# A change to a kernel

A Trainium2 kernel in raw Bass. Each change is traced through the code before it is run; then its result is given, and at the end why.

## The inputs

From the reference program:

~~~python
D_MODEL = 1024
BATCH = 1
SEQ = 256
DEPTH = 2
DEC_BATCH = 1
DEC_SEQ = 256
PAST_LEN = 128
GRID_W = 64
N_MIXERS = 2
N_RWKV = (DEPTH + 1) // 2
N_ATTN = DEPTH // 2
RW_HEAD = 64
RW_HEADS = D_MODEL // RW_HEAD
LORA_W = 64
LORA_A = 64
LORA_V = 32
LORA_G = 128
GN_EPS = 64e-5
AT_HEAD = 128
AT_QH = D_MODEL // AT_HEAD
AT_KVH = 2
AT_GROUP = AT_QH // AT_KVH
Q_BLOCK = 128
ROPE_THETA = 10000.0
D_FF = 2816
NORM_EPS = 1e-6
F32 = jnp.float32
kernel_name = 'hybrid_rwkv7_axial_gqa_encoder'
_drawn_inputs = setup_inputs
def setup_inputs(seed: int = 0) -> dict:
    key = jax.random.key(seed)
    ks = iter(jax.random.split(key, 48))
    D, F, H, N = D_MODEL, D_FF, RW_HEADS, RW_HEAD
    NR, NA = N_RWKV, N_ATTN
    def nrm(shape, scale):
        return jax.random.normal(next(ks), shape, F32) * scale
    def uni(shape, lo, hi):
        return jax.random.uniform(next(ks), shape, F32, lo, hi)
    qkv_w = (AT_QH + 2 * AT_KVH) * AT_HEAD
    return {
        'x_prompt': nrm((BATCH, SEQ, D), 1.0),
        'x_sample': nrm((DEC_BATCH, DEC_SEQ, D), 1.0),
        'c_prompt': nrm((BATCH, D), 1.0),
        'c_sample': nrm((DEC_BATCH, D), 1.0),
        'ada_w': nrm((DEPTH, D, 6 * D), 0.5 * D ** -0.5),
        'ada_b': nrm((DEPTH, 6 * D), 0.02),
        'norm_g': 1.0 + nrm((DEPTH, 4, D), 0.02),
        'rw_mu': uni((NR, 6, D), 0.0, 1.0),
        'rw_rkv': nrm((NR, 3, D, D), D ** -0.5),
        'rw_w0': uni((NR, 2, D), -6.0, -1.0),
        'rw_wA': nrm((NR, 2, D, LORA_W), D ** -0.5),
        'rw_wB': nrm((NR, 2, LORA_W, D), 0.1 * LORA_W ** -0.5),
        'rw_a0': nrm((NR, 2, D), 0.1),
        'rw_aA': nrm((NR, 2, D, LORA_A), D ** -0.5),
        'rw_aB': nrm((NR, 2, LORA_A, D), 0.1 * LORA_A ** -0.5),
        'rw_gA': nrm((NR, D, LORA_G), D ** -0.5),
        'rw_gB': nrm((NR, LORA_G, D), LORA_G ** -0.5),
        'rw_kk': 0.85 + nrm((NR, D), 0.02),
        'rw_ka': 1.0 + nrm((NR, D), 0.02),
        'rw_rk': nrm((NR, H, N), 0.1),
        'rw_lnx': jnp.stack([1.0 + nrm((NR, D), 0.02), nrm((NR, D), 0.02)], axis=1),
        'rw_o': nrm((NR, D, D), D ** -0.5),
        'rw_v0': nrm((NR - 1, D), 0.1),
        'rw_vA': nrm((NR - 1, D, LORA_V), D ** -0.5),
        'rw_vB': nrm((NR - 1, LORA_V, D), LORA_V ** -0.5),
        'at_qkv': nrm((NA, D, qkv_w), D ** -0.5),
        'at_qk_g': 1.0 + nrm((NA, 2, AT_HEAD), 0.02),
        'at_o': nrm((NA, D, D), D ** -0.5),
        'ffn_up': nrm((DEPTH, D, 2 * F), D ** -0.5),
        'ffn_conv_w': nrm((DEPTH, 3, F), 3 ** -0.5),
        'ffn_conv_b': nrm((DEPTH, F), 0.02),
        'ffn_down': nrm((DEPTH, F, D), F ** -0.5),
    }
def setup_inputs(seed=0):
    import zlib
    import numpy as np
    out = dict(_drawn_inputs(seed))
    spreads = {}
    factors = {'norm_g': 2.855,
     'rw_wA': 38.657,
     'rw_wB': 37.186,
     'rw_a0': 4.645,
     'rw_aA': 4.864,
     'rw_aB': 4.948,
     'rw_kk': 38.84,
     'rw_ka': 4.883,
     'at_qk_g': 8.0,
     'ffn_conv_b': 7.969}
    for name, (base, spread) in spreads.items():
        noise = np.random.default_rng([zlib.crc32(name.encode()), seed]).standard_normal(out[name].shape)
        drawn = base * np.exp(spread * noise) if base else spread * noise
        out[name] = __import__('jax').numpy.asarray(drawn.astype(out[name].dtype))
    for name, factor in factors.items():
        out[name] = (out[name] * factor).astype(out[name].dtype)
    return out
~~~

## The kernel

This version passes the check below. Parts that the changes do not touch are left out, as marked.

~~~python
from contextlib import ExitStack
import numpy as np
import concourse.bass as bass
from concourse import mybir
F32 = mybir.dt.float32
F32R = mybir.dt.float32r
ALU = mybir.AluOpType
ACT = mybir.ActivationFunctionType
AX_X = mybir.AxisListType.X
P = 128
D = 1024
KT = D // P
NSEQ = 2
SEQ = 256
TOK = NSEQ * SEQ
DEPTH = 2
# ... lines 17 to 19 left out
NDIR = 2
C = 64
NCH = TOK // C
# ... lines 23 to 30 left out
C_ADAB = 0
C_NORM = C_ADAB + DEPTH * 48
C_MU = C_NORM + DEPTH * 4 * KT
C_PAIR = C_MU + 6 * KT
NPP = 9
C_QKG = C_PAIR + KT * NPP
C_FFN = C_QKG + 2
NPARAM = C_FFN + DEPTH * FT * 4
K_ONES = 0
K_BLK = K_ONES + P
K_ID = K_BLK + P
K_GM = K_ID + P
K_NT = K_GM + NDIR * P
K_M1 = K_NT + NDIR * C
K_LV = K_M1 + NDIR * C
K_RES = K_LV + NDIR * LEVELS * C
K_COS = K_RES + TOK
K_SIN = K_COS + SEQ
K_EPS = K_SIN + SEQ
K_SEL = K_EPS + 2
K_EYE = K_SEL + NSEQ
NCONST = K_EYE + C
CG = 32
NCG = P // CG
def constants():
# ... lines 56 to 61 left out
    for n in range(NDIR):
        before = (i[:, None] < i[None, :]) if n == 0 else (i[:, None] > i[None, :])
# ... lines 64 to 68 left out
        t[:, K_M1 + n * C:K_M1 + (n + 1) * C] = np.tile((before.T & same(2)) | np.eye(C, dtype=bool), (2, 1))
# ... lines 70 to 79 left out
    t[:, K_COS:K_COS + SEQ] = np.tile(np.cos(ang).T, (2, 1))
# ... lines 81 to 87 left out
def encoder_trunk(nc, xT, cT, params, consts, ada_w, proj_w, lora_a, pair_w, gate_w, sel_w, rw_o, at_kv, at_q, at_o,
                  ffn_up, ffn_down, yT):
    ctx = ExitStack()
    ADA = 4
    ADA_PAIRS = KT - 2
    LATE_FIRST = ADA + ADA_PAIRS
    LATE_ROUNDS = (DEPTH * 6 * D // TOK - LATE_FIRST) // 2
    MC = TOK // P
    with ctx:
        sb = lambda name, shape: ctx.enter_context(nc.sbuf_tensor(name, shape, F32))
        sem = lambda name: ctx.enter_context(nc.semaphore(name))
        x_res = sb("x_res", [P, KT, TOK])
        pt = sb("pt", [P, NPARAM])
        ct = sb("ct", [P, NCONST])
        mod = sb("mod", [P, DEPTH * 6 * KT, NSEQ])
        gs = sb("gs", [P, KT, NSEQ])
        csil = sb("csil", [P, KT, CG])
        derived = sb("derived", [P, KT, 2])
        pcur = sb("pcur", [P, NPP + 2])
        fcur = sb("fcur", [P, 2, 4])
# ... lines 108 to 114 stand in the diff
        def view(*tensors):
            with ExitStack() as here:
                return [here.enter_context(nc.sbuf_tensor(name, shape, kind)) for name, shape, kind in tensors]
        h_pad, o_res, area = view(
            ("h_pad", [P, KT, NSEQ, SEQ + 2], F32),
            ("o_res", [P, KT, TOK], F32),
            ("area", [P, AREA], F32))
        h_lo_pad, h_hi, ff_hi, ff_lo, ffs, split_w, raw_w = view(
            ("h_lo_pad", [P, KT, NSEQ, SEQ + 2], F32R),
# ... lines 124 to 147 left out
        ps = ctx.enter_context(nc.psum_tensor("ps", [P, 8, 512], F32))
        k_all, r_all, v_all = (big[:, n * KT * TOK:(n + 1) * KT * TOK].rearrange("p (k t) -> p k t", k=KT) for n in range(3))
        projections = ((k_all, 2), (r_all, 0), (v_all, 3))
        mix_out = k_all
# ... lines 152 to 165 left out
        nt, mt, mc, xc = (part(1024).rearrange("p (n c s) -> p n c s", n=NDIR, c=NCH) for _ in range(4))
# ... lines 167 to 179 left out
        x0s = ring[:, 1, 6 * TOK:6 * TOK + 256].rearrange("p (n q i) -> p n q i", n=NDIR, q=NSEQ)
# ... lines 181 to 183 left out
        sq2 = (gm_flat[:, 0:TOK], gm_flat[:, TOK:2 * TOK])
        NTMP = 4
# ... lines 186 to 191 stand in the diff
        key_sq = tuple(area[:, BIG + 12 * 1024 + n * TOK:BIG + 12 * 1024 + (n + 1) * TOK] for n in range(4))
        x_mix = tuple(ring[:, 0, n * TOK:(n + 1) * TOK] for n in range(2))
        mix4 = tuple(ring[:, 0, n * TOK:(n + 1) * TOK] for n in range(2, 6))
        lora_w = ring[:, 1, 0:3 * D]
        arf = arn_odd
        h_lo = h_lo_pad[:, :, :, 1:SEQ + 1]
        att_hi = ff_hi[:, 0:KT, :]
        FU = NSEQ * (SEQ + 2)
        u_pad = tuple(ffs[:, n * FU:(n + 1) * FU].rearrange("p (q t) -> p q t", q=NSEQ) for n in range(2))
        conv = tuple(ffs[:, 2 * FU + n * TOK:2 * FU + (n + 1) * TOK] for n in range(2))
        out_sq = conv
        out_sum = sx[:, 0, :, :, :].rearrange("p n q i -> p (n q i)")
# ... lines 204 to 222 left out
        ones = ct[:, K_ONES:K_ONES + P]
        blk = ct[:, K_BLK:K_BLK + P]
        ident = ct[:, K_ID:K_ID + P]
        seqs = lambda ap: ap.rearrange("p (q t) -> p q t", q=NSEQ)
# ... lines 227 to 232 left out
        late_rows = tuple(sx[:, n, :, :, :].rearrange("p n q i -> p (n q i)") for n in range(2))
        chunks = lambda ap: ap.rearrange("p (c t) -> p c t", c=NCH)
# ... lines 235 to 241 stand in the diff
        all_done = sem("all_done")
# ... lines 243 to 249 stand in the diff
        proj_even, proj_odd = sem("proj_even"), sem("proj_odd")
        ada_row, ada_cols, ada_taken = sem("ada_row"), sem("ada_cols"), sem("ada_taken")
        late_in, late_done, late_row, late_cols, late_taken = (pair_of(n) for n in (
            "late_in", "late_done", "late_row", "late_cols", "late_taken"))
        sq_ready, sq_used = sem("sq_ready"), sem("sq_used")
# ... lines 255 to 260 stand in the diff
        piece_in = [sem(f"piece_in{r}") for r in range(NRAW)]
        w_hi, w_lo, w_used = sem("w_hi"), sem("w_lo"), sem("w_used")
        copied = sem("copied")
# ... lines 264 to 272 left out
        head_sum = sem("head_sum")
        kdf, kd_sum, bon_in = sem("kdf"), sem("kd_sum"), sem("bon_in")
# ... lines 275 to 281 stand in the diff
        x0_mm, x0_ev, u_mm, u_ev = (sem(n) for n in ("x0_mm", "x0_ev", "u_mm", "u_ev"))
        s_mm, s_ev, states_out = sem("s_mm"), sem("s_ev"), sem("states_out")
        y_mm, y_in = sem("y_mm"), sem("y_in")
        mean_mm, centred, dev_sq, var_mm, var_root = (sem(n) for n in (
# ... lines 286 to 292 stand in the diff
        a_tr, a_te, a_pv, a_o = sem("a_tr"), sem("a_te"), sem("a_pv"), sem("a_o")
# ... lines 294 to 302 left out
            def wait(self, n=None):
                if self.n:
                    self.eng.wait_ge(self.own, self.n if n is None else n)
# ... lines 306 to 330 left out
        def _(sp):
# ... lines 332 to 361 left out
            def mlp(l):
                def up(i, late=False):
                    for r in range(NRAW):
                        load(pieces_.n + NRAW * i + r, r, ffn_up[l, i, r], D)
                        if late and r >= 2:
                            sp.wait_ge(late_done[r - 2], i)
                            late_load(i, r - 2)
                if l == 0:
                    up(0)
                    sp.wait_ge(moving, 2 * KT)
# ... lines 372 to 381 left out
            sp.wait_ge(lora_mm, 1)
            def modulation_half(n):
                src = blocks(ada_w[ADA + n // 2])[:, :, n % 2 * 2 * P:(n % 2 + 1) * 2 * P]
                sp.dma_start(pair_blk, src).then_inc(pair_ada_in, 16)
            modulation_half(0)
            sp.dma_start(gbt[:], gate_w[0]).then_inc(gate_in, 16)
            for i in range(-2, KT):
                if i + 3 < KT:
                    sp.wait_ge(projected, 4 * (i + 3))
                    sp.dma_start(pair_cols, pair_w[i + 3]).then_inc(pair_in, 16)
                if i >= 1:
                    sp.wait_ge(gate_mm, i)
                    sp.dma_start(gbt[:], gate_w[i]).then_inc(gate_in, 16)
                for n in (2 * i, 2 * i + 1):
                    if 0 <= n < 2 * ADA_PAIRS - 1:
# ... lines 397 to 403 stand in the diff
                load(pieces_.n + m, m, at_kv[m], D)
            pieces_.add(2 * KVH)
            with sp.Fori(0, QH // 2) as i:
                for s in range(2):
                    load(pieces_.n + 2 * i + s, s, at_q[i, s], D, 2)
# ... lines 409 to 411 left out
            for k in range(0, KT, 2):
                sp.wait_ge(scaled_used, 7 * KT + k + 2)
                sp.dma_start(yT[:, k:k + 2], x_res[:, k:k + 2]).then_inc(stored, 16)
            sp.wait_ge(stored, 16 * KT // 2)
        @block.tensor
# ... lines 417 to 428 stand in the diff
                wh, wl = split_w[:, s, 0], split_w[:, s, 1]
                total = tiles if total is None else total
                for k in range(tiles):
                    if fresh:
                        pe.wait_ge(moving, moved[0] + k + 1)
                    o, t = k * P, first + k
                    mm(bank, wh[:, o:o + P], hi[:, t], start=(t == 0), stop=False)
                    mm(bank, wh[:, o:o + P], lo[:, t], start=False, stop=False)
                    last = mm(bank, wl[:, o:o + P], hi[:, t], start=False, stop=(t == total - 1))
                last.then_inc(w_used, 1)
            moved = [0]
            sums = [0]
# ... lines 441 to 447 stand in the diff
                        pe.wait_ge(copied, w.copies + 4 * i + m + 1)
# ... lines 449 to 451 left out
            def modulation(bank, blk):
                for k in range(KT):
                    g = k % NCG * CG
                    last = mm(bank[g:g + CG, :], csil[:, k, :], blk[:, k, :], start=(k < NCG), stop=(k >= KT - NCG))
                return last
            def mlp(l):
# ... lines 458 to 476 left out
                with pe.Fori(0, KT // 2) as i:
                    for s in range(2):
                        pe.wait_ge(copied, w.copies + 2 * i + s + 3)
# ... lines 480 to 487 left out
            def selected(out, rows):
                for m in range(TOK // P):
                    last = mm(out[:, 2 * m:2 * m + 2], rows[:, m * P:(m + 1) * P], ct[:, K_SEL:K_SEL + NSEQ],
                              start=True, stop=True)
                return last
            def ada(n):
                pe.wait_ge(ada_in[n], 16)
                modulation(ps[:, 1 + n, :], ada_blk[n]).then_inc(ada_done, 1)
                if n == 0:
                    pe.wait_ge(ct_in, 16)
# ... lines 498 to 504 stand in the diff
                pe.wait_ge(proj_odd if m % 2 else proj_even, j * KT // 2 + m // 2 + 1)
# ... lines 506 to 582 left out
            def group_mean(b):
# ... lines 584 to 586 left out
                mm(ps[:, 6, :], blk, o_res[:, b, :], start=True, stop=True).then_inc(mean_mm, 1)
# ... lines 588 to 594 left out
            def system(q):
                if q:
                    pe.wait_ge(tr_in, 5 * q)
# ... lines 598 to 604 left out
            def first_factors(q):
                pe.wait_ge(ident_in, q + 1)
                for c in range(NCH):
# ... lines 608 to 614 stand in the diff
                        swapped = mm(ps[a:b, 5, o], ident[lo:hi, lo:hi], xc[lo:hi, 1, c, :], start=True, stop=True)
                        last = mm(ps[lo:hi, 3, o], xc[lo:hi, 1, c, :], ident[lo:hi, lo:hi], start=True, stop=True)
# ... lines 617 to 650 left out
            def grams(q):
                for g in range(6):
                    bank = (4, 5, 2, 3)[g % 4]
# ... lines 654 to 670 left out
            def transposed(q, groups):
                for g in groups:
                    bank = (2, 3, 4, 5, 1)[g]
# ... lines 674 to 677 left out
                    for c in range(NCH):
                        for lo, hi in halves:
                            src = (kbn[q % 2][lo:hi, g // 2, c, (g % 2) * C:(g % 2 + 1) * C] if g < 4
# ... lines 681 to 698 left out
            def solved(p, j):
# ... lines 700 to 705 left out
                if j < CPS - 1:
                    for n, q in lanes:
                        c = chunk(n, q, j)
                        for lo, hi in halves:
                            o = ps[lo:hi, 0, 256 + (2 * n + q) * C:256 + (2 * n + q + 1) * C]
                            mm(o, kb[lo:hi, n, 0, c, :], vt[lo:hi, c, :], start=(n == q == 0), stop=False, skip_group_check=True)
                            if j > 0:
                                mm(o, ident[lo:hi, lo:hi], states[lo:hi, j, n, q, :], start=False, stop=False,
                                   skip_group_check=True)
                    from_values(p, j + 1)
            def next_state(p, j):
                pe.wait_ge(u_ev, CPS * p + j + 1)
                for n, q in lanes:
                    for lo, hi in halves:
                        last = mm(ps[lo:hi, 0, 256 + (2 * n + q) * C:256 + (2 * n + q + 1) * C],
                                  kb[lo:hi, n, 1, chunk(n, q, j), :], ut[lo:hi, j, n, q, :], start=False, stop=True,
                                  skip_group_check=True)
                last.then_inc(s_mm, 1)
            def outputs(p):
# ... lines 725 to 732 left out
                for n in range(NDIR):
                    for c in range(NCH):
                        for lo, hi in halves:
                            mm(ps[lo:hi, 0, c * C:(c + 1) * C], vt[lo:hi, c, :], gk[lo:hi, n, c, C:P], start=False, stop=False,
                               skip_group_check=True)
# ... lines 738 to 905 left out
            norm_sums()
# ... lines 907 to 909 left out
        def _(act):
            A = nc.scalar.activation
# ... lines 912 to 917 stand in the diff
                    if base + k >= 2:
                        act.wait_ge(sq_used, base + k - 1)
                    if norms[0]:
# ... lines 921 to 927 stand in the diff
                act.wait_ge(out_sq_added, outs[0] * KT + k + 1)
                A(out_sq[slot], bank, ACT.Square).then_inc(out_sq_in, 1)
# ... lines 930 to 936 stand in the diff
                for k in range(KT):
                    act.wait_ge(scaled, base + k + 1)
                    for q in range(NSEQ):
                        last = A(h_in[:, k, q, :], tmp4[k % NTMP][:, q * SEQ:(q + 1) * SEQ], ACT.Identity,
                                 scale=gs[:, k, q:q + 1], bias=mod[:, (6 * l + shift) * KT + k, q:q + 1])
                    last.then_inc(scaled_used, 1)
                    if split is not None and k % 2:
                        act.wait_ge(scaled_used, (norms[0] - 1) * KT + k + 1)
                        A(seqs(split[:, k, :]), h_in[:, k], ACT.Copy).then_inc(h_high_odd, 1)
# ... lines 946 to 948 left out
            def high(n, r, count, cols=D):
# ... lines 950 to 952 left out
                A(split_w[:, r % 2, 0, 0:cols], raw_w[:, r, 0:cols], ACT.Copy).then_inc(w_hi, 1)
            def high_input(finished, before):
                for k in range(KT):
                    act.wait_ge(finished, before + k + 1)
                    A(o_hi[:, k, :], o_res[:, k, :], ACT.Copy).then_inc(h_high, 1)
            def square():
# ... lines 959 to 965 stand in the diff
                def late_columns(i, s):
                    m = TOK // P
                    act.wait_ge(late_cols[s], i + 1)
                    A(mod[:, bass.ds(m * (LATE_FIRST + s) + 2 * m * i, m), :],
                      ps[:, 6 + s, 0:2 * m].rearrange("p (m q) -> p m q", m=m), ACT.Copy).then_inc(late_taken[s], 1)
                def up_round(i, cols, late=False):
                    for s in range(2):
# ... lines 973 to 979 left out
                        A(conv[s], ps[:, 2 * s, :], ACT.Identity, scale=fcur[:, s, 1:2],
                          bias=fcur[:, s, 3:4]).then_inc(u_ready, 1)
# ... lines 982 to 984 left out
                        for x in range(2):
                            if late and s == 0:
                                act.wait_ge(late_done[x], i + 1)
                                A(late_rows[x], ps[:, 6 + x, :], ACT.Copy).then_inc(late_row[x], 1)
                            elif late:
                                late_columns(i, x)
                def down_round(i, ahead):
                    for s in range(2):
                        for h in range(2):
                            n = w.n + NRAW * i + 2 * s + h
# ... lines 995 to 1001 stand in the diff
                if l == 0:
                    with act.Fori(0, LATE_ROUNDS) as i:
                        up_round(i, D, True)
                with act.Fori(LATE_ROUNDS if l == 0 else 0, FT // 2 - 1) as i:
# ... lines 1006 to 1012 stand in the diff
            act.wait_ge(c_in, 16)
            A(csil[:], csil[:], ACT.Silu).then_inc(c_ready, 1)
            def project_out(j):
                for m in range(0, KT, 2):
                    act.wait_ge(proj_mm, j * KT + m + 1)
                    A(projections[j][0][:, m, :], ps[:, m, :], ACT.Copy).then_inc(proj_even, 1)
            def columns_out(count, bank, first):
                act.wait_ge(ada_cols, count)
                A(mod[:, bass.ds(MC * first, MC), :], ps[:, bank, 0:2 * MC].rearrange("p (m q) -> p m q", m=MC),
                  ACT.Copy).then_inc(ada_taken, 1)
            def ada(n):
                act.wait_ge(ada_done, n + 1)
                A(ada_rows[n], ps[:, 1 + n, :], ACT.Copy).then_inc(ada_row, 1)
            ada(0)
            act.wait_ge(x_in, 16)
# ... lines 1028 to 1033 left out
            def affine(k):
                if k == 0:
                    act.wait_ge(gains_in, 1)
                act.wait_ge(scaled, k + 1)
                for q in range(NSEQ):
                    last = A(h_in[:, k, q, :], tmp4[k % NTMP][:, q * SEQ:(q + 1) * SEQ], ACT.Identity,
                             scale=gs[:, k, q:q + 1], bias=mod[:, k, q:q + 1])
                last.then_inc(scaled_used, 1)
# ... lines 1042 to 1057 left out
            for m in range(KT):
                if m >= 4:
                    act.wait_ge(key_sq_used, m - 3)
                A(key_sq[m % 4], k_all[:, m, :], ACT.Square,
                  scale=pt[:, C_PAIR + NPP * m + 4:C_PAIR + NPP * m + 5]).then_inc(key_sq_in, 1)
# ... lines 1063 to 1202 left out
            def root_of(n, s):
                act.wait_ge(a_ss, n + 1)
                A(q_root[s], ps[:, 2 + s, 0:8].rearrange("p (b x) -> p b x", x=2)[:, :, 0], ACT.Sqrt, scale=float(D // AH),
                  bias=ct[:, K_EPS:K_EPS + 1]).then_inc(a_rt, 1)
# ... lines 1207 to 1222 left out
            def heads(j, ahead):
                for s in range(2):
# ... lines 1225 to 1227 left out
                    for b in range(4):
                        last = A(prob[:, b, :], ps[:, 4 + b // 2, (b % 2) * SEQ:(b % 2 + 1) * SEQ], ACT.Exp,
                                 scale=q_scale[s][:, b:b + 1], bias=stat[:, 4 + b:5 + b], accum_out=stat[:, 8 + b:9 + b])
# ... lines 1231 to 1257 left out
        def _(dve):
            own = Own(dve, dve_own)
            V = nc.vector
            norms, posts, others = [0], [0], [0]
            def gains(l, norm, part_, pre):
                g = pt[:, C_NORM + (4 * l + norm) * KT:C_NORM + (4 * l + norm + 1) * KT].unsqueeze(2).broadcast_to([P, KT, NSEQ])
# ... lines 1264 to 1272 stand in the diff
                highs[odd] += 1
                dve.wait_ge(s, highs[odd])
                V.tensor_tensor(lo, src, hi.bitcast(F32), ALU.subtract).then_inc(moving, 1)
            def biases(lo, hi):
                b = pt[:, C_ADAB + lo:C_ADAB + hi].unsqueeze(2).broadcast_to([P, hi - lo, NSEQ])
                if hi <= LATE_FIRST * MC:
                    dve.wait_ge(ada_taken, hi // MC)
                else:
                    for s in range(2):
# ... lines 1282 to 1297 stand in the diff
                    for k in range(KT - 2, KT):
                        low_input(h_in[:, k], h_lo[:, k], seqs(hi[:, k, :]), k % 2)
                norms[0] += 1
            outs = [0]
            def add_output_squares():
                own.wait()
                own(V.memset(out_sum, 0.0))
                for k in range(KT):
                    dve.wait_ge(out_sq_in, outs[0] * KT + k + 1)
                    own.wait()
                    if k:
# ... lines 1309 to 1334 stand in the diff
                with dve.Fori(0, FT // 2) as i:
                    for s in range(2):
                        own.wait()
                        V.tensor_copy(fcur[:, s, :], pt[:, bass.ds(C_FFN + 4 * (l * FT + s) + 8 * i, 4)]).then_inc(fcols, 1)
                    for s in range(2):
                        dve.wait_ge(u_ready, l * FT + 2 * i + s + 1)
                        own.wait()
                        own(V.scalar_tensor_tensor(seqs(conv[s]), u_pad[s][:, :, 0:SEQ], fcur[:, s, 0:1], seqs(conv[s]),
# ... lines 1343 to 1359 left out
            dve.sem_inc(copied, NRAW)
# ... lines 1361 to 1365 left out
            dve.wait_ge(x_in, 16)
            pair_tab = pt[:, C_PAIR:C_PAIR + KT * NPP].rearrange("p (k n) -> p k n", n=NPP)
            own.wait()
            own(V.tensor_scalar(derived[:, :, 0:1], pair_tab[:, :, 4:5], -1.0, None, ALU.mult))
# ... lines 1370 to 1376 stand in the diff
                V.tensor_tensor(tmp4[k % NTMP], x_res[:, k, :], rs, ALU.mult).then_inc(scaled, 1)
            own.wait()
            for k in range(NTMP):
                normed(k)
            biases(0, ADA * MC)
            gains(0, 0, 1, True)
            own.wait()
            dve.sem_inc(gains_in, 1)
            norms[0] += 1
            mu = lambda n, k: pt[:, C_MU + n * KT + k:C_MU + n * KT + k + 1]
# ... lines 1387 to 1399 left out
            for k in range(KT):
                hk = h_pad[:, k]
                dve.wait_ge(scaled_used, k + 1)
# ... lines 1403 to 1511 left out
            def solution(p, j):
                dve.wait_ge(u_mm, CPS * p + j + 1)
                V.tensor_copy(ut[:, j], ps[:, 1, 0:256].rearrange("p (n q i) -> p n q i", n=NDIR, q=NSEQ)).then_inc(u_ev, 1)
            def state(p, j):
                dve.wait_ge(s_mm, (CPS - 1) * p + j + 1)
                V.tensor_tensor(states[:, j + 1], ps[:, 0, 256:512].rearrange("p (n q i) -> p n q i", n=NDIR, q=NSEQ),
                                pend[:, p % 2, :, :, j:j + 1].broadcast_to([P, NDIR, NSEQ, C]), ALU.mult).then_inc(s_ev, 1)
            def stage(i):
                p, q, r, b = i, i + 1, i + 2, i - 1
                scans, solves, prepares, norms_ = 0 <= p < KT, 0 <= q < KT, 1 <= r < KT, 0 <= b < KT
                if solves:
                    eight = lambda ap: ap.unsqueeze(1).broadcast_to([P, NCH, C])
                    dve.wait_ge(sys, 2 * q + 1)
                    V.tensor_tensor(nt[:, 0], chunks(ps[:, 2, :]), eight(ct[:, K_NT:K_NT + C]), ALU.mult).then_inc(sys_in, 1)
                    dve.wait_ge(sys, 2 * q + 2)
                    own(V.tensor_tensor(nt[:, 1], chunks(ps[:, 3, :]), eight(ct[:, K_NT + C:K_NT + 2 * C]), ALU.mult))
# ... lines 1528 to 1534 stand in the diff
                    pair_columns(r)
# ... lines 1536 to 1542 left out
                for l in range(LEVELS):
                    if solves:
                        for n in range(NDIR):
# ... lines 1546 to 1548 left out
                            V.tensor_tensor(xc[:, n, :, :], chunks(ps[:, 4 + n, :]), msk, ALU.mult).then_inc(xev[n], 1)
# ... lines 1550 to 1591 left out
                if solves:
                    for g in range(6):
                        dve.wait_ge(gram, 6 * q + g + 1)
                        n, x = (g // 2, g % 2) if g < 4 else (g - 4, 0)
                        bank = (4, 5, 2, 3)[g % 4]
# ... lines 1597 to 1600 left out
                        else:
                            msk = ct[:, K_GM + n * P + C:K_GM + (n + 1) * P].unsqueeze(1).broadcast_to([P, NCH, C])
                            V.tensor_tensor(gb[:, n, :, :], chunks(ps[:, bank, :]), msk, ALU.mult).then_inc(gram_in, 1)
# ... lines 1604 to 1608 left out
            products(0, 0)
            products(0, 1)
# ... lines 1611 to 1627 stand in the diff
                own.wait()
                own(V.tensor_tensor(seqs(swp[x])[0:C], seqs(raw[x])[C:P], sinb[C:P], ALU.mult))
# ... lines 1630 to 1641 left out
            def normalise(x, dst, n):
# ... lines 1643 to 1645 left out
                V.tensor_tensor(dst, rot[x], ars[x], ALU.mult).then_inc(a_q, 1)
# ... lines 1647 to 1652 left out
            def heads(j, ahead):
# ... lines 1654 to 1671 left out
                for s in range(2):
# ... lines 1673 to 1675 left out
                    V.tensor_copy(o_res[:, h, :], ps[:, s, :]).then_inc(a_o, 1)
                own.wait()
            own.loop_start()
            with dve.Fori(0, 2) as j:
                heads(j, True)
# ... lines 1681 to 1694 stand in the diff
            G = nc.gpsimd
            norms = [0]
            posts = [0]
            def u_pads():
                for s in range(2):
                    G.memset(u_pad[s][:, :, 0:1], 0.0)
                    G.memset(u_pad[s][:, :, SEQ + 1:SEQ + 2], 0.0)
            def high_input(hi):
                for k in range(0, KT, 2):
                    pool.wait_ge(scaled_used, norms[0] * KT + k + 1)
# ... lines 1705 to 1728 left out
            def post_norm(src):
                posts[0] += 1
                pool.wait_ge(rstd, posts[0])
                base = norms[0] * KT
                for k in range(KT):
                    if k in OWN_PRODUCTS:
                        continue
                    if base + k >= NTMP:
                        pool.wait_ge(scaled_used, base + k - NTMP + 1)
                    G.tensor_tensor(tmp4[k % NTMP], src[:, k, :], rs, ALU.mult).then_inc(out_scaled, 1)
                norms[0] += 1
            G.memset(h_pad[:, :, :, 0:1], 0.0)
            G.memset(h_pad[:, :, :, SEQ + 1:SEQ + 2], 0.0).then_inc(pads_in, 1)
            norms[0] += 1
            for n in range(3 * KT):
                pool.wait_ge(proj_hi, n + 1)
                G.tensor_tensor(split_p[:, n % 2, 1], raw_p[:, n % NRAW, :], split_p[:, n % 2, 0].bitcast(F32),
# ... lines 1746 to 1752 stand in the diff
                m1 = ct[:, K_M1:K_M1 + C].unsqueeze(1).broadcast_to([P, NCH, C])
                G.tensor_tensor(mt[:, 0], nt[:, 0], m1, ALU.mult).then_inc(ident_in, 1)
# ... lines 1755 to 1806 left out
def kernel(x_prompt, x_sample, c_prompt, c_sample, ada_w, ada_b, norm_g, rw_mu, rw_rkv, rw_w0, rw_wA, rw_wB,
# ... lines 1808 to 1813 left out
    xT = x.transpose(2, 0, 1).reshape(KT, P, TOK).transpose(1, 0, 2)
# ... lines 1815 to 1837 left out
    first = [tiles(arr(w)[0].transpose(1, 0, 2).reshape(D, P))[0].reshape(P, D) for w in (rw_wA, rw_aA)]
# ... lines 1839 to 1862 left out
~~~

## The check

Each version is built for the chip and then run in the instruction-level simulator with its race detector on. The run must end, and the outputs must be finite and agree with the reference within bounds. A version can fail by a data race, a semaphore race, a deadlock, NaN or inf, wrong values, a read of memory that it has not written, or a refusal by the build. The simulator fills memory that was never written with NaN and refuses most reads of bytes that still belong to an earlier tile. The race detector takes semaphore waits and drains, with what follows from them, as order. Queue order serves between TensorE's matmuls and transposes, except in the row-tile case below; on another engine it does not order a compute instruction's write after an earlier compute instruction's read, whatever the distance. It also counts as data races, when nothing orders them, two engines on one PSUM bank and 32-partition quadrant, reads included; two matmuls from different row tiles of one tiling mode into one bank and quadrant; and two Pool instructions in which different Q7 cores both read or both write the same 16 partitions, the cores being counted from each operand's start partition. A wait on an engine's compute instruction covers its earlier compute instructions. Most reads of SBUF or PSUM bytes last written under another tensor's name are refused, padding included.

## Change 1, to the kernel above

~~~diff
--- before.py
+++ after.py
@@ -108,7 +108,8 @@
         sx = sb("sx", [P, 2, NDIR, NSEQ, P])
         pend = sb("pend", [P, 2, NDIR, NSEQ, CPS])
         gbt = sb("gbt", [P, P])
-        warm = sb("warm", [P, 4])
+        warm = sb("warm", [P, 8])
+        roots = warm[:, 4:8]
         SLOT, PIECE, NRAW = 27 * P, D_FF // 2, 4
         BIG, SCAN = 3 * KT * TOK, 15 * 1024
         AREA = BIG + SCAN + 2 * SLOT + 3 * TOK
@@ -186,6 +187,7 @@
         tmp4 = tuple(gm_flat[:, n * TOK:(n + 1) * TOK] for n in (2, 3, 5, 7))
         rs = gm_flat[:, 4 * TOK:5 * TOK]
         hsum = gm_flat[:, 6 * TOK:7 * TOK]
+        diag = hsum
         mixb = kb_flat
         pair_cols = ring[:, 0, 24 * P:27 * P]
         head_sel = area[:, BIG + 14 * 1024 + 256:BIG + 14 * 1024 + 768]
@@ -235,7 +237,7 @@
         pc = lambda n: pcur[:, n:n + 1]
         halves = ((0, C), (C, P))
         across = ((0, C, C, P), (C, P, 0, C))
-        OWN_PRODUCTS = (0, 3, 6)
+        OWN_PRODUCTS = (0, 1, 4)
         pair_of = lambda name: [sem(f"{name}{n}") for n in range(2)]
         c_in, ct_in, x_in, pt_in = sem("c_in"), sem("ct_in"), sem("x_in"), sem("pt_in")
         c_ready, pads_in = sem("c_ready"), sem("pads_in")
@@ -243,7 +245,7 @@
         dve_own, pool_own = sem("dve_own"), sem("pool_own")
         pe_tick, act_tick, dve_tick, pool_tick = sem("pe_tick"), sem("act_tick"), sem("dve_tick"), sem("pool_tick")
         ada_in = [sem(f"ada_in{n}") for n in range(ADA)]
-        pair_ada_in, ada_done, gains_in = sem("pair_ada_in"), sem("ada_done"), sem("gains_in")
+        pair_ada_in, ada_done = sem("pair_ada_in"), sem("ada_done")
         proj_in = [sem(f"proj_in{r}") for r in range(NRAW)]
         proj_hi, proj_lo, proj_used, proj_mm = sem("proj_hi"), sem("proj_lo"), sem("proj_used"), sem("proj_mm")
         x_mixed, x_high, x_low = sem("x_mixed"), sem("x_high"), sem("x_low")
@@ -255,6 +257,7 @@
         out_sq_in, out_sq_added = sem("out_sq_in"), sem("out_sq_added")
         out_sum_mm = sem("out_sum_mm")
         root, rstd = sem("root"), sem("rstd")
+        diag_in, spread_mm, gains_in = sem("diag_in"), sem("spread_mm"), sem("gains_in")
         scaled, out_scaled = sem("scaled"), sem("out_scaled")
         scaled_used = sem("scaled_used")
         h_high, h_high_odd, moving = sem("h_high"), sem("h_high_odd"), sem("moving")
@@ -275,7 +278,7 @@
         scanned, cum, expd = sem("scanned"), sem("cum"), sem("expd")
         prod, prep = sem("prod"), sem("prep")
         sys, sys_in, gram, gram_in = sem("sys"), sem("sys_in"), sem("gram"), sem("gram_in")
-        tr, tr_in, ident_in, ident_back = sem("tr"), sem("tr_in"), sem("ident_in"), sem("ident_back")
+        tr, tr_in, ident_in = sem("tr"), sem("tr_in"), sem("ident_in")
         side_mm, side_in = sem("side_mm"), sem("side_in")
         xmm, xev, mmm, mev = (pair_of(n) for n in ("xmm", "xev", "mmm", "mev"))
         tmm, tev, fmm, fev = (pair_of(n) for n in ("tmm", "tev", "fmm", "fev"))
@@ -286,7 +289,6 @@
             "mean_mm", "centred", "dev_sq", "var_mm", "var_root"))
         dev_inv, y_scaled = sem("dev_inv"), sem("y_scaled")
         gate_in, gate_mm, gated = sem("gate_in"), sem("gate_mm"), sem("gated")
-        x_back = sem("x_back")
         a_ev, a_ss, a_rt, a_q = sem("a_ev"), sem("a_ss"), sem("a_rt"), sem("a_q")
         v_tr, v_in = sem("v_tr"), sem("v_in")
         a_sc, a_mx, a_ex, a_p = sem("a_sc"), sem("a_mx"), sem("a_ex"), sem("a_p")
@@ -397,7 +399,7 @@
                         sp.wait_ge(ada_done, ADA + n + 1)
                         modulation_half(n + 1)
             square(rw_o, False)
-            sp.dma_start(x_res[:], xT).then_inc(x_back, 16)
+            sp.dma_start(x_res[:], xT).then_inc(x_in, 16)
             late_load(0, 0)
             mlp(0)
             for m in range(2 * KVH):
@@ -417,12 +419,28 @@
         def _(pe):
             mm, tp = nc.tensor.matmul, nc.tensor.transpose
             norms = [0]
+            spreads = [0]
+            def first_norm_sums():
+                for k in range(KT):
+                    pe.wait_ge(sq_ready, k + 1)
+                    mm(ps[:, 0, :], ones, sq2[k % 2], start=(k == 0), stop=(k == KT - 1)).then_inc(sq_used, 1)
+                norms[0] += 1
+            def token_sums(bank, squares, first, final):
+                for b in range(4):
+                    last = mm(ps[:, bank, 2 * b:2 * b + 2], squares[:, b * P:(b + 1) * P], ones[:, 0:2],
+                              start=(first and b == 0), stop=final, skip_group_check=True)
+                return last
+            def spread(bank):
+                spreads[0] += 1
+                pe.wait_ge(diag_in, spreads[0])
+                mm(ps[:, bank, :], ones, diag, start=True, stop=True).then_inc(spread_mm, 1)
             def norm_sums():
                 base = norms[0] * KT
                 for k in range(KT):
                     pe.wait_ge(sq_ready, base + k + 1)
-                    mm(ps[:, 0, :], ones, sq2[k % 2], start=(k == 0), stop=(k == KT - 1)).then_inc(sq_used, 1)
+                    token_sums(0, sq2[k % 2], k == 0, k == KT - 1).then_inc(sq_used, 1)
                 norms[0] += 1
+                spread(5)
             w = Pieces()
             def piece(n, s, bank, hi, lo, tiles, first=0, total=None, fresh=False):
                 pe.wait_ge(w_lo, n + 1)
@@ -441,7 +459,8 @@
             def output_sum():
                 sums[0] += 1
                 pe.wait_ge(out_sq_added, 2 + sums[0] * KT)
-                mm(ps[:, 7, :], ones, out_sum, start=True, stop=True).then_inc(out_sum_mm, 1)
+                token_sums(7, out_sum, True, True).then_inc(out_sum_mm, 1)
+                spread(6)
             def square(hi, lo):
                 with pe.Fori(0, 2) as i:
                     for m in range(NRAW):
@@ -498,7 +517,7 @@
                 pe.wait_ge(ada_row, n + 1)
                 selected(ps[:, (5, 6, 7, 1)[n], :], ada_rows[n]).then_inc(ada_cols, 1)
             ada(0)
-            norm_sums()
+            first_norm_sums()
             for n in range(1, ADA):
                 ada(n)
             def evicted(j, m):
@@ -608,7 +627,7 @@
                     for lo, hi in halves:
                         last = mm(ps[lo:hi, 2, c * C:(c + 1) * C], mt[lo:hi, 0, c, :], ident[lo:hi, lo:hi], start=True, stop=True)
                 last.then_inc(mmm[0], 1)
-                pe.wait_ge(ident_back, q + 1)
+                pe.wait_ge(sys_in, 2 * q + 2)
                 for c in range(NCH):
                     o = slice(c * C, (c + 1) * C)
                     for lo, hi, a, b in across:
@@ -912,6 +931,14 @@
             norms = [0]
             gq, gk = pt[:, C_QKG:C_QKG + 1], pt[:, C_QKG + 1:C_QKG + 2]
             pres, outs = [0], [0]
+            def token_roots(bank):
+                A(roots, ps[:, bank, 0:8].rearrange("p (b x) -> p b x", x=2)[:, :, 0], ACT.Sqrt,
+                  bias=ct[:, K_EPS:K_EPS + 1]).then_inc(root, 1)
+            def gained(dst, bank, k):
+                act.wait_ge(gains_in, outs[0] + 2)
+                for q in range(NSEQ):
+                    last = A(dst[:, k, q * SEQ:(q + 1) * SEQ], bank[:, q * SEQ:(q + 1) * SEQ], ACT.Identity, scale=gs[:, k, q:q + 1])
+                last.then_inc(copied, 1)
             def norm_squares():
                 base = pres[0] * KT
                 for k in range(KT):
@@ -921,7 +948,10 @@
                         act.wait_ge(scaled_used, (norms[0] - 1) * KT + k + 1)
                     A(sq2[k % 2], x_res[:, k, :], ACT.Square).then_inc(sq_ready, 1)
                 act.wait_ge(sq_used, base + KT)
-                A(rs, ps[:, 0, :], ACT.Sqrt, bias=ct[:, K_EPS:K_EPS + 1]).then_inc(root, 1)
+                if pres[0]:
+                    token_roots(0)
+                else:
+                    A(rs, ps[:, 0, :], ACT.Sqrt, bias=ct[:, K_EPS:K_EPS + 1]).then_inc(root, 1)
                 norms[0] += 1
                 pres[0] += 1
             def output_squares(k, slot, bank):
@@ -930,7 +960,9 @@
             def output_root():
                 outs[0] += 1
                 act.wait_ge(out_sum_mm, outs[0])
-                A(rs, ps[:, 7, :], ACT.Sqrt, bias=ct[:, K_EPS:K_EPS + 1]).then_inc(root, 1)
+                token_roots(7)
+                act.wait_ge(spread_mm, 2 * outs[0] - 1)
+                A(rs, ps[:, 6, :], ACT.Copy).then_inc(rstd, 1)
                 norms[0] += 1
             def norm_affine(l, shift, split=None):
                 base = (pres[0] - 1) * KT
@@ -959,7 +991,7 @@
                 for m in range(KT):
                     used(w.n + m)
                     output_squares(m, m % 2, ps[:, m % NRAW, :])
-                    A(mix_out[:, m, :], ps[:, m % NRAW, :], ACT.Copy).then_inc(copied, 1)
+                    gained(mix_out, ps[:, m % NRAW, :], m)
                     high(w.n + m + 2, (m + 2) % NRAW, w.slot[(m + 2) % NRAW] + (m + 2) // NRAW)
                 w.add(KT)
             def mlp(l, last_mlp):
@@ -995,7 +1027,7 @@
                             used(n)
                             if h == 1:
                                 output_squares(2 * i + s, s, ps[:, 4 + s, :])
-                                A(o_res[:, bass.ds(2 * i + s, 1), :], ps[:, 4 + s:5 + s, :], ACT.Copy).then_inc(copied, 1)
+                                gained(o_res, ps[:, 4 + s, :], 2 * i + s)
                             r = (2 * s + h + 2) % NRAW
                             if s == 0 or ahead:
                                 high(n + 2, r, w.slot[r] + i + s, D if s == 1 and ahead == D else PIECE)
@@ -1006,7 +1038,7 @@
                     up_round(i, D)
                 up_round(FT // 2 - 1, PIECE)
                 w.add(2 * FT)
-                with act.Fori(0, KT // 2 - 1) as i:
+                for i in range(KT // 2 - 1):
                     down_round(i, PIECE)
                 down_round(KT // 2 - 1, 0 if last_mlp else D)
                 w.add(2 * KT)
@@ -1264,9 +1296,21 @@
                 m = mod[:, (6 * l + part_) * KT:(6 * l + part_ + 1) * KT, :]
                 own.wait()
                 own(V.scalar_tensor_tensor(gs[:], m, 1.0 if pre else 0.0, g, ALU.add, ALU.mult))
+            spreads = [0]
             def inverse_root():
                 dve.wait_ge(root, norms[0] + 1)
-                return V.reciprocal(rs, rs)
+                own.wait()
+                own(V.reciprocal(roots, roots))
+                own.wait()
+                V.scalar_tensor_tensor(diag.rearrange("p (b t) -> p b t", b=4), ident.unsqueeze(1).broadcast_to([P, 4, P]), float(D),
+                                       roots.unsqueeze(2).broadcast_to([P, 4, P]), ALU.mult, ALU.mult).then_inc(diag_in, 1)
+                spreads[0] += 1
+                dve.wait_ge(spread_mm, spreads[0])
+            def output_gains(l, norm, part_):
+                g = pt[:, C_NORM + (4 * l + norm) * KT:C_NORM + (4 * l + norm + 1) * KT].unsqueeze(2).broadcast_to([P, KT, NSEQ])
+                m = mod[:, (6 * l + part_) * KT:(6 * l + part_ + 1) * KT, :]
+                own.wait()
+                V.tensor_tensor(gs[:], m, g, ALU.mult).then_inc(gains_in, 1)
             highs = [0, 0]
             def low_input(src, lo, hi, odd=0):
                 s = h_high_odd if odd else h_high
@@ -1282,16 +1326,14 @@
                         dve.wait_ge(late_taken[s], 1 + LATE_ROUNDS)
                 own(V.tensor_tensor(mod[:, lo:hi, :], mod[:, lo:hi, :], b, ALU.add))
             def pre_norm(l, norm, scale_part, hi=None):
-                own.wait()
-                own(inverse_root())
                 gains(l, norm, scale_part, True)
-                own.wait()
+                inverse_root()
                 base = norms[0] * KT
                 for k in range(KT):
                     if base + k >= NTMP:
                         dve.wait_ge(scaled_used, base + k - NTMP + 1)
                     own.wait()
-                    V.tensor_tensor(tmp4[k % NTMP], x_res[:, k, :], rs, ALU.mult).then_inc(scaled, 1)
+                    V.tensor_tensor(tmp4[k % NTMP], x_res[:, k, :], ps[:, 5, :], ALU.mult).then_inc(scaled, 1)
                     if hi is not None and k >= 2:
                         low_input(h_in[:, k - 2], h_lo[:, k - 2], seqs(hi[:, k - 2, :]), k % 2)
                 if hi is not None:
@@ -1309,26 +1351,18 @@
                         dve.wait_ge(out_sq_added, 2 + outs[0] * KT + k)
                     V.tensor_tensor(out_sum, out_sum, out_sq[k % 2], ALU.add).then_inc(out_sq_added, 1)
                 outs[0] += 1
-            def post_norm(l, norm, gate_part, src):
-                gains(l, norm, gate_part, False)
-                own.wait()
-                inverse_root().then_inc(rstd, 1)
-                posts[0] += 1
-                dve.wait_ge(rstd, posts[0])
+            def post_norm(src):
+                inverse_root()
                 base = norms[0] * KT
                 for k in range(KT):
                     if k in OWN_PRODUCTS:
                         dve.wait_ge(scaled_used, base + k - NTMP + 1)
-                        own(V.tensor_tensor(tmp4[k % NTMP], src[:, k, :], rs, ALU.mult))
+                        own(V.tensor_tensor(tmp4[k % NTMP], src[:, k, :], ps[:, 6, :], ALU.mult))
+                        own.wait()
                     else:
                         others[0] += 1
                         dve.wait_ge(out_scaled, others[0])
-                    for q in range(NSEQ):
-                        xs = x_res[:, k, q * SEQ:(q + 1) * SEQ]
-                        own.wait()
-                        last = V.scalar_tensor_tensor(xs, tmp4[k % NTMP][:, q * SEQ:(q + 1) * SEQ], gs[:, k, q:q + 1], xs,
-                                                      ALU.mult, ALU.add)
-                    last.then_inc(scaled_used, 1)
+                    V.tensor_tensor(x_res[:, k, :], x_res[:, k, :], tmp4[k % NTMP], ALU.add).then_inc(scaled_used, 1)
                 norms[0] += 1
             def mlp(l):
                 own.loop_start()
@@ -1370,7 +1404,8 @@
             own.wait()
             own(V.tensor_scalar(derived[:, :, 1:2], pair_tab[:, :, 5:6], -1.0, 1.0, ALU.mult, ALU.add))
             own.wait()
-            own(inverse_root())
+            dve.wait_ge(root, 1)
+            own(V.reciprocal(rs, rs))
             def normed(k):
                 if k >= NTMP:
                     dve.wait_ge(scaled_used, k - NTMP + 1)
@@ -1528,7 +1563,7 @@
                     own.wait()
                     own(V.tensor_tensor(nt[:, 1], nt[:, 1], eight(ct[:, K_EYE:K_EYE + C]), ALU.add))
                     own.wait()
-                    V.tensor_tensor(xc[:, 1], nt[:, 1], eight(ct[:, K_M1 + C:K_M1 + 2 * C]), ALU.mult).then_inc(ident_back, 1)
+                    V.tensor_tensor(xc[:, 1], nt[:, 1], eight(ct[:, K_M1 + C:K_M1 + 2 * C]), ALU.mult).then_inc(sys_in, 1)
                 if q == 0:
                     bonus(0, 1)
                 if prepares:
@@ -1611,17 +1646,19 @@
             bonus(0, 0)
             for i in range(-1, KT + 1):
                 stage(i)
+            biases(ADA * MC, LATE_FIRST * MC)
+            output_gains(0, 1, 2)
             for k in range(KT):
                 low_input(o_res[:, k, :], o_lo[:, k, :], o_hi[:, k, :])
             add_output_squares()
-            biases(ADA * MC, LATE_FIRST * MC)
-            dve.wait_ge(x_back, 16)
-            post_norm(0, 1, 2, mix_out)
+            dve.wait_ge(x_in, 32)
+            post_norm(mix_out)
             pre_norm(0, 2, 4, h_hi)
             mlp(0)
             biases(LATE_FIRST * MC, DEPTH * 6 * KT)
+            output_gains(0, 3, 5)
             add_output_squares()
-            post_norm(0, 3, 5, o_res)
+            post_norm(o_res)
             pre_norm(1, 0, 1, att_hi)
             def rotate(x, n, query=False):
                 dve.wait_ge(a_ev, n + 1)
@@ -1681,14 +1718,16 @@
                 own.loop_end()
             heads(2, True)
             heads(3, False)
+            output_gains(1, 1, 2)
             for k in range(KT):
                 low_input(o_res[:, k, :], o_lo[:, k, :], o_hi[:, k, :])
             add_output_squares()
-            post_norm(1, 1, 2, mix_out)
+            post_norm(mix_out)
             pre_norm(1, 2, 4, h_hi)
             mlp(1)
+            output_gains(1, 3, 5)
             add_output_squares()
-            post_norm(1, 3, 5, o_res)
+            post_norm(o_res)
         @block.gpsimd
         def _(pool):
             own = Own(pool, pool_own)
@@ -1746,7 +1785,7 @@
                                 ALU.subtract).then_inc(proj_lo, 1)
             barrier(pool)
             def ident(q):
-                pool.wait_ge(sys_in, q + 1)
+                pool.wait_ge(sys_in, 2 * q + 1)
                 one = ct[:, K_EYE:K_EYE + C].unsqueeze(1).broadcast_to([P, NCH, C])
                 own(G.tensor_tensor(nt[:, 0], nt[:, 0], one, ALU.add))
                 own.wait()
~~~

### Trace

1. Hunks in order.
 - `warm` grows to [P, 8], and `roots` is `warm[:, 4:8]`.
 - `diag` aliases `hsum`, which is `gm_flat` block 6.
 - `OWN_PRODUCTS` becomes (0, 1, 4).
 - `gains_in` is declared later; `diag_in` and `spread_mm` are new.
 - `ident_back` is folded into `sys_in`, and `x_back` into `x_in`.
 - PE: `first_norm_sums` keeps the old form. `token_sums` writes 8 columns of bank 0 or 7. `spread` writes bank 5 or 6.
 - ACT: `token_roots`, `gained`, a Copy of bank 6 into `rs`, and an unrolled down loop.
 - DVE: new `inverse_root`, `output_gains`, and norm products that read banks 5 and 6 directly. `post_norm` loses its gains, `rstd` increment and `rstd` wait.
 - Pool: `ident` waits on `2 * q + 1`.

2. Scale of the new arithmetic. `root_of` uses `scale=float(D // AH)` on sums, which implies that `ones` holds 1/D; the constant's own line is left out. `token_sums` then gives mean squares, one token per partition. `diag` is `ident * D * root`, and `ones` times `diag` sums one non-zero row per column: (1/D) * D * root. Each column of the spread bank holds 1/rms of token b*128+t on every partition, and four blocks of 128 make 512 columns. The first norm keeps `V.reciprocal(rs, rs)` behind `dve.wait_ge(root, 1)`. The values agree.

3. Accumulation bits. For k=0, b=0 the matmul has `start=True`, which clears the bits of the whole bank; b=1..3 find clear bits and overwrite; k=1..7 accumulate. The Trainium skill's PSUM page states exactly this for one first matmul per bank with disjoint columns. ACT reads `0:8` with every second column, all of them written. This is sound.

4. `sys_in` counts. Per q, DVE increments once at `nt[:, 0]` (2q+1) and once at `xc[:, 1]` (2q+2). For q=0 Pool waits for 1 and PE for 2; for q=7, 15 and 16. Both increments come from one engine in order, so no wait can be met by the wrong one. Any other waiter in left-out lines is not shown.

5. `x_in`. SP's first load brings 16; the reload brings 32; DVE waits for 32 before `post_norm(mix_out)`. ACT and DVE waited for 16 long before the reload is issued. No confusion arises.

6. `gains_in`. `dve.sem_inc(gains_in, 1)` makes 1, and the four `output_gains` calls make 2, 3, 4, 5. `gained` waits for `outs[0] + 2`, which is 2, 3, 4, 5, because `outs` rises in `output_root` after the columns. Can it deadlock? DVE issues `output_gains(0, 1, 2)` before `low_input`, so ACT's first `gained` in `square` does not depend on the DVE additions that follow it. In the MLP it follows the up loop, and `biases` waits for `late_taken`, which the up rounds produce. The `ada_taken` increments sit in left-out ACT lines; their place in the stages is not shown.

7. `gs` overwrites. `gains` in `pre_norm` rewrites `gs` after `post_norm`, whose `inverse_root` waited for `root`. That ACT instruction follows every `gained`, and a wait on an engine's compute instruction covers its earlier compute instructions. `output_gains` overwrites `gs` after `u_ready` or attention results that follow ACT's affine reads. Ordered.

8. `roots` and `diag` reuse. ACT writes `roots`, DVE inverts it and increments `diag_in`, PE waits for `diag_in` and increments `spread_mm`. After an output norm ACT itself waits for `spread_mm`. After a pre-norm the next `token_roots(7)` follows `out_sum_mm`, issued by PE behind its `diag_in` wait. DVE waits for `spread_mm` before it can write `diag` again. Closed.

9. `spread_mm` numbering. The order is output, pre, output, pre, output, pre, output: 1 to 7. ACT waits for `2 * outs[0] - 1`: 1, 3, 5, 7, all output spreads. DVE's own counter runs 1 to 7. The numbers are right.

10. Who reads bank 6 after the output spread? On ACT:
 `act.wait_ge(spread_mm, 2 * outs[0] - 1)` and then `A(rs, ps[:, 6, :], ACT.Copy).then_inc(rstd, 1)`.
 On DVE, `inverse_root` ends with `dve.wait_ge(spread_mm, spreads[0])`, and `post_norm` goes on with
 `own(V.tensor_tensor(tmp4[k % NTMP], src[:, k, :], ps[:, 6, :], ALU.mult))` for k=0.
 At the first output norm both wait for `spread_mm` >= 1 and both are released by the same matmul. Does anything else separate them?

11. Candidates for k=0: `dve.wait_ge(scaled_used, base + k - NTMP + 1)` has base 8, giving 8 + 0 - 4 + 1 = 5. The first norm's eight affine columns satisfied this long ago. `rstd`, which ACT's Copy raises, is waited for only by Pool: `pool.wait_ge(rstd, posts[0])`. The former `dve.wait_ge(rstd, posts[0])` was removed. ACT's Copy waits for nothing from DVE beyond `spread_mm`. So on every schedule nothing orders the ACT read of bank 6 against the DVE read of it at k=0, over all 128 partitions.

12. Does a read beside a read count? The check says two engines on one bank and quadrant race, reads included. The Trainium skill's PSUM page likewise reports ScalarE reads beside VectorE reads raising the collision, with wrong data for the readers. k=1 repeats the case: it waits only for `scaled_used` 6 and the DVE's own work. By k=2, `out_scaled` from Pool lies behind `rstd`, so k=4 is ordered. The fault is confined to k=0 and 1 of each output norm, and recurs in all four.

13. Remaining places. Bank 5 in `pre_norm` has DVE as its only reader after `spread(5)`; ACT's `token_roots(0)` touches bank 0. Bank 6 was used by the late columns, whose `late_taken` DVE awaits before the additions that PE needs for `output_sum`. `tensor_tensor` has one PSUM and one SBUF input, which is legal. Pool never touches PSUM. The unrolled `down_round` uses integer k for `gs[:, k, q:q+1]`, and `copied` still gets one increment per column.

14. Weighing. The arithmetic, counts and buffer reuse hold on the printed lines. The one fault is the unordered pair of reads on bank 6 by ACT and DVE in the first output norm, present on every schedule and reached before any output is compared. The forecast is that the race detector reports a PSUM bank conflict there.

Verdict before the run: it fails with a data race (chance of passing: 4 in 100).

### Result

The version failed with a data race.

~~~text
PsumBankConflict: PSUM bank conflict (core 0): DVE READ(ps) and the earlier Activation READ(ps) both use PSUM bank 6, partitions 0-31, and nothing orders them: the earlier instruction is Activation instruction #499 and engine DVE is only synchronized with Activation instructions through #498.
Prior Instruction I-12018 : ACT Activation wait:S[spread_mm]>=1 out=[dt.float32@area_set+18432:[[36096, 128], [1, 512]]] in=[dt.float32@ps_set+3072:[[4096, 128], [1, 512]], 0, 1, 0] func=ActivationFunctionType.Copy  update:S[rstd]++1
Current Instruction I-14178 : DVE TensorTensor wait:S[scaled_used]>=5 out=[dt.float32@area_set+17408:[[36096, 128], [1, 512]]] in=[dt.float32@area_set:[[36096, 128], [1, 512]], dt.float32@ps_set+3072:[[4096, 128], [1, 512]]] op=AluOpType.mult  update:S[dve_own]++1
~~~

## Trying a fix

Steps 10 and 11 found this fault: the ACT Copy of bank 6 (I-12018, #499) waits for `spread_mm` 1, while DVE TensorTensor I-14178 waits for `scaled_used` 5 and is ordered only through Activation #498. DVE lacks a wait for `rstd`, which that Copy raises.

~~~diff
--- before.py
+++ after.py
@@ -1354,4 +1354,6 @@
             def post_norm(src):
                 inverse_root()
+                posts[0] += 1
+                dve.wait_ge(rstd, posts[0])
                 base = norms[0] * KT
                 for k in range(KT):
~~~

DVE now waits for the ACT Copy to finish before its first read of bank 6, in all four output norms: `rstd` rises once per `output_root`, and `posts` counts 1 to 4. The Copy needs only `spread_mm`, which PE has already raised, so no wait cycle arises. Bank 5 has only DVE as reader. The remaining risk is a later fault that the first one hid, such as a buffer order or count resting on left-out lines. Chance of passing: 88 in 100.

The patched version passed the check.

The run confirms that waiting for `rstd` in `post_norm` closes the conflict in the simulator; the patched version was not run on a chip. The patch cures the fault and keeps the change, giving up only DVE's first products beside the Copy. The forecast's "Bank 5 has only DVE as reader" holds only for the spread: in the down rounds ACT reads `ps[:, 4 + s, :]`, bank 5 at s=1.

## Why change 1 failed

The rule that decides the case comes from the check: two engines' reads of one PSUM bank and quadrant need an order between them, and being released by the same matmul gives none. Before the change DVE itself raised and awaited `rstd` and multiplied by `rs` in SBUF; there was no spread bank, and ACT alone read the bank of the sums. A chip is exposed too: the Trainium skill's PSUM page reports ScalarE reads beside VectorE reads raising `PSUM_COLLISION`, with wrong data.

The trace in hindsight. Steps 10 to 12 decided it, and they hold. The recount agrees: thresholds 5 and 6 for k=0 and 1, output spreads 1, 3, 5, 7, and `gains_in` 2 to 5. Two side clauses are inexact. In step 6 one of the `ada_taken` increments is printed, in `columns_out`; the calls of `columns_out` are left out. In step 7 `output_gains(0, 1, 2)` follows neither `u_ready` nor attention; DVE's `dve.wait_ge(scaled_used, k + 1)` of the first norm puts it behind ACT's affine reads, so the conclusion stands.

The pass of the patched version settles, for the simulator, what rested on left-out lines: step 2's 1/D in `ones`, step 4's unseen waiters on `sys_in`, and the calls that raise step 6's `ada_taken`. The recurrence at k=1 and in later output norms was not run unpatched, since the first conflict ended the check.

To carry over. When a change lets a second engine read a PSUM bank and quadrant that another engine also reads, check that something other than the producing matmul's semaphore orders the two reads.
